# A change to a kernel

A Trainium2 kernel in raw Bass. Each change is traced through the code before it is run; then its result is given, and at the end why.

## The inputs

From the reference program:

~~~python
D_MODEL = 1024
BATCH = 1
SEQ = 2048
DEPTH = 1
CHUNK = 64
NORM_EPS = 1e-6
L2_EPS = 1e-6
CONV_WIDTH = D_MODEL // 2
CONV_K = 3
HGRN_HEADS = 4
HGRN_DK = 128
HGRN_DV = 128
HGRN_WIDTH = HGRN_HEADS * HGRN_DK
GDN_QK_HEADS = 4
GDN_V_HEADS = 8
GDN_DK = 128
GDN_DV = 128
GDN_CONV_K = 4
GDN_QK_WIDTH = GDN_QK_HEADS * GDN_DK
GDN_V_WIDTH = GDN_V_HEADS * GDN_DV
N_BRANCHES = 3
IN_SPLITS = (CONV_WIDTH, CONV_WIDTH, CONV_WIDTH, CONV_WIDTH,
             HGRN_WIDTH, HGRN_WIDTH, HGRN_HEADS * HGRN_DV, HGRN_HEADS * HGRN_DV,
             GDN_QK_WIDTH, GDN_QK_WIDTH, GDN_V_WIDTH, GDN_V_HEADS, GDN_V_HEADS, GDN_V_WIDTH,
             N_BRANCHES * D_MODEL)
IN_COLS = sum(IN_SPLITS)
MIN_F = 1e-30
kernel_name = "hybrid_conv_hgrn2_gdn_gated_merge"
_drawn_inputs = setup_inputs
def setup_inputs(seed: int = 0) -> dict:
    key = jax.random.key(seed)
    ks = jax.random.split(key, 16)
    f32 = jnp.float32
    nrm = lambda k, shape, scale: jax.random.normal(k, shape, f32) * scale
    dt = jnp.exp(jax.random.uniform(ks[7], (DEPTH, GDN_V_HEADS), f32, np.log(1e-3), np.log(1e-1)))
    return {
        "x": nrm(ks[0], (BATCH, SEQ, D_MODEL), 1.0),
        "norm_w": 1.0 + nrm(ks[1], (DEPTH, D_MODEL), 0.02),
        "w_in": nrm(ks[2], (DEPTH, D_MODEL, IN_COLS), D_MODEL ** -0.5),
        "b_gate": nrm(ks[3], (DEPTH, N_BRANCHES * D_MODEL), 0.1),
        "conv_a": nrm(ks[4], (DEPTH, CONV_K, CONV_WIDTH), CONV_K ** -0.5),
        "conv_c": nrm(ks[5], (DEPTH, GDN_CONV_K, 2 * GDN_QK_WIDTH + GDN_V_WIDTH), GDN_CONV_K ** -0.5),
        "a_log": jnp.log(jax.random.uniform(ks[6], (DEPTH, GDN_V_HEADS), f32, 1.0, 16.0)),
        "dt_bias": dt + jnp.log(-jnp.expm1(-dt)),
        "lower_bounds": nrm(ks[8], (DEPTH, HGRN_WIDTH), 0.5),
        "hgrn_norm_w": 1.0 + nrm(ks[9], (DEPTH, HGRN_DV), 0.02),
        "gdn_norm_w": 1.0 + nrm(ks[10], (DEPTH, GDN_DV), 0.02),
        "w_out_a": nrm(ks[11], (DEPTH, CONV_WIDTH, D_MODEL), CONV_WIDTH ** -0.5),
        "w_out_b": nrm(ks[12], (DEPTH, HGRN_HEADS * HGRN_DV, D_MODEL), (HGRN_HEADS * HGRN_DV) ** -0.5),
        "w_out_c": nrm(ks[13], (DEPTH, GDN_V_WIDTH, D_MODEL), GDN_V_WIDTH ** -0.5),
        "w_o": nrm(ks[14], (DEPTH, D_MODEL, D_MODEL), D_MODEL ** -0.5),
        "final_norm_w": 1.0 + nrm(ks[15], (D_MODEL,), 0.02),
    }
def setup_inputs(seed=0):
    import zlib
    import numpy as np
    out = dict(_drawn_inputs(seed))
    spreads = {}
    factors = {'norm_w': 3.089,
     'b_gate': 3.016,
     'hgrn_norm_w': 8.0,
     'gdn_norm_w': 8.0,
     'final_norm_w': 2.861}
    for name, (base, spread) in spreads.items():
        noise = np.random.default_rng([zlib.crc32(name.encode()), seed]).standard_normal(out[name].shape)
        drawn = base * np.exp(spread * noise) if base else spread * noise
        out[name] = __import__('jax').numpy.asarray(drawn.astype(out[name].dtype))
    for name, factor in factors.items():
        out[name] = (out[name] * factor).astype(out[name].dtype)
    return out
~~~

## The kernel

This version passes the check below. Parts that the changes do not touch are left out, as marked.

~~~python
from contextlib import ExitStack
import concourse.bass as bass
from concourse import mybir
F32 = mybir.dt.float32
F32R = mybir.dt.float32r
I32 = mybir.dt.int32
ALU = mybir.AluOpType
ACT = mybir.ActivationFunctionType
P = 128
LEVELS = P.bit_length() - 1
BLK = 512
EPS = 1e-6
# ... lines 13 to 16 left out
SILU_TABLES = "silu_and_others"
# ... lines 18 to 168 left out
def norm_and_transpose(nc, dm, io, keep, h_dram, front):
# ... lines 170 to 177 left out
    with ExitStack() as c:
        sb = lambda n, s, d=F32: c.enter_context(nc.sbuf_tensor(n, s, d))
# ... lines 180 to 202 left out
        raw_of = {P1: B11, P2: B21, P3: B22, P5: B11, P7: B12, P6: B22, P4: B21}
        highs = (P1, P2, P3, P5, P7, P6, P4)
        dve_lows = (P1, P2, P3, P5, P7, P6, P4)
        sums = {P5: 1, P7: 2, P6: 3, P4: 4}
# ... lines 207 to 211 left out
        with nc.Block() as block:
            @block.sync
            def _(sp):
# ... lines 215 to 218 left out
                def store(t):
                    sp.wait_ge(weighed, 2 * t + 2)
                    sp.dma_start(hd[:, :, t * P:(t + 1) * P], ht[:, t % HT, :, :]).then_inc(h_out[t % HT], 16)
# ... lines 222 to 225 left out
                for t in range(2, T):
                    load(t)
                    if t - XIN - 1 >= first:
                        store(t - XIN - 1)
# ... lines 230 to 232 left out
                for t in range(T - XIN - 1, T):
                    store(t)
# ... lines 235 to 244 left out
            def _(act):
# ... lines 246 to 261 left out
                def high(j):
                    if j in sums:
                        act.wait_ge(b_sum, sums[j])
                    else:
                        act.wait_ge(weighed, 2 * (per if j in (P1, P2) else first))
# ... lines 267 to 272 left out
                nc.scalar.preload_act_table_set(TABLES)
                after = {4: [lambda: high(P1)], 5: [lambda: high(P2)], 6: [lambda: keep_small(0)], 8: [lambda: high(P3)],
                         10: [lambda: high(P5), lambda: keep_small(1)], 11: [lambda: high(P7)], 12: [lambda: high(P6)],
                         13: [lambda: high(P4)], 14: [lambda: keep_small(2)]}
# ... lines 277 to 327 left out
            def _(dve):
# ... lines 329 to 344 left out
                def block_sum(j):
                    if j == P5:
                        dve.wait_ge(weighed, 2 * first)
                        dve.wait_ge(summed, first)
                        dve.wait_ge(b_low, dve_lows.index(P1) + 1)
                    elif j == P7:
                        dve.wait_ge(b_sum, sums[P5])
                    elif j == P6:
                        dve.wait_ge(b_low, dve_lows.index(P3) + 1)
                        dve.wait_ge(b_sum, sums[P7])
                    else:
                        dve.wait_ge(b_low, dve_lows.index(P2) + 1)
                        dve.wait_ge(b_sum, sums[P6])
                    of = lambda b: hraw[:, b, :, :]
                    to, a, b = {P5: (B11, B12, B11), P7: (B12, B22, B12), P6: (B22, B22, B11), P4: (B21, B21, B22)}[j]
# ... lines 360 to 369 left out
                after = {5: [lambda: low(P1)], 6: [lambda: low(P2)], 7: [lambda: table(0)], 8: [lambda: block_sum(P5)],
                         9: [lambda: block_sum(P7), lambda: low(P3)], 10: [lambda: block_sum(P6)], 11: [lambda: block_sum(P4), lambda: low(P5)],
                         12: [lambda: table(1), lambda: low(P7)], 13: [lambda: low(P6)], 14: [lambda: low(P4)], 15: [lambda: table(2)]}
# ... lines 373 to 395 left out
P1, P2, P3, P4, P5, P6, P7 = range(7)
# ... lines 397 to 402 left out
def project(nc, dm, io, keep, front, h_dram, s_dram, y_dram, g_dram):
# ... lines 404 to 406 left out
    SB, HK = dm.seq // (2 * BLK), K // 2
    pairs = []
    for sb in range(SB):
        for g in range(groups):
            v = 2 * g
            pairs += [(sb, g, "conv", (dm.c_q + g * P, dm.c_k + g * P), (tiles["q"] + g, tiles["k"] + g), (g, dm.qh + g)),
# ... lines 413 to 419 left out
        for n in range(0, 3 * K, 2):
            pairs.append((sb, n, "gate", (dm.gates + n * P, dm.gates + (n + 1) * P), (n, n + 1), None))
    N = len(pairs)
    assert N % SB == 0
    last_of = [sb * (N // SB) + N // SB - 1 for sb in range(SB)]
    kind = [x[2] for x in pairs]
    def before(p):
        return p - 1 if p > 0 and p - 1 not in last_of else None
    product_no, form_no = {}, {}
    for p in range(N):
        q = before(p)
        for of, j in ((p, P1), (q, P4), (p, P2), (q, P3), (p, P6), (p, P5), (p, P7)):
            if of is not None:
                product_no[of, j] = len(product_no) + 1
        if p in last_of:
            for j in (P4, P3):
                product_no[p, j] = len(product_no) + 1
    for p in range(-1, N):
        for of, j in ((p + 1, P1), (p, P4), (p + 1, P2), (p, P3), (p + 1, P6), (p + 1, P5), (p + 1, P7)):
# ... lines 439 to 462 left out
    with ExitStack() as c:
# ... lines 464 to 467 left out
        wh, wl = (lambda j: front["w0_high"][:] if j == P1 else wh_rest[:, w_at[j], :, :]), (
            lambda j: front["w0_low"][:] if j == P1 else wl_rest[:, w_at[j], :, :])
        w_at = {j: n for n, j in enumerate((P2, P3, P4, P5, P6, P7))}
# ... lines 471 to 491 left out
        s_made = sem("s_made")
        m1_ready, u2_ready, u3_ready = sem("m1_ready"), sem("u2_ready"), sem("u3_ready")
        c11, c22, c12 = sem("c11"), sem("c22"), sem("c12")
        x_act, x_dve = sem("x_act"), sem("x_dve")
        b_high, b_low_pool, b_low_dve, b_sum = sem("b_high"), sem("b_low_pool"), sem("b_low_dve"), sem("b_sum")
        by_act, by_dve, conved, posted = sem("by_act"), sem("by_dve"), sem("conved"), sem("posted")
        exped, ranged, logged, z_silu = sem("exped"), sem("ranged"), sem("logged"), sem("z_silu")
        out_done = front["out_done"]
        keys_in, k1_in, hin_in, zin_in = sem("keys_in"), sem("k1_in"), sem("hin_in"), sem("zin_in")
        nil_made, nil_out, sq_made, sq_sum, rn_made, qk_made, la_made, gb_sum, dec_made, dm_made, kq_made, ak_made, aq_made = (
            sem(n) for n in ("nil_made", "nil_out", "sq_made", "sq_sum", "rn_made", "qk_made", "la_made", "gb_sum", "dec_made", "dm_made",
                             "kq_made", "ak_made", "aq_made"))
        ak_out, x_in, x_set, x_banked, x_step, xi_made, xi_out = (sem(n) for n in ("ak_out", "x_in", "x_set", "x_banked", "x_step", "xi_made", "xi_out"))
        x_steps = 2 * (SUB - 2)
        zeroed, step, masks_set, masks_cut = sem("zeroed"), sem("step"), sem("masks_set"), sem("masks_cut")
        tail_v, tail_a = sem("tail_v"), sem("tail_a")
        half = lambda p, u, k: raw[p % 2][:, u, HK * k:HK * k + HK, :]
        place = lambda p, j: {P1: half(p, 0, 0), P2: half(p, 0, 1), P4: half(p, 1, 1), P5: s1[:], P6: half(p, 0, 0),
                              P7: half(p, 1, 0), P3: half(p, 0, 1)}[j]
        of_unit = lambda p, u, t: craw[:, p % 2, u, 3 + t * BLK:3 + (t + 1) * BLK]
        wide = lambda t: t.rearrange("p (a b) n -> p a (b n)", b=2)
        lows_of = lambda j: bl[:, j, :, :].bitcast(F32)
        b_place = {"b11": work[:], "b12": lows_of(P2), "b22": lows_of(P6), "b21": lows_of(P5), "b21_again": lows_of(P4),
                   "b22_again": lows_of(P3)}
        b_free = {"b12": P2, "b22": P6, "b21": P5, "b21_again": P4, "b22_again": P3}
        b_block = {"b11": (0, 0), "b12": (0, 1), "b22": (1, 1), "b21": (1, 0), "b21_again": (1, 0), "b22_again": (1, 1)}
# ... lines 518 to 524 stand in the diff
        def halves(j):
            return (j[0], slice(HK // 2 * j[1], HK // 2 * (j[1] + 1))) if isinstance(j, tuple) else (j, slice(0, HK))
        def split_parts(j):
            of, k = halves(j)
            if of == P7:
                return t3[:], bh[:, of, k, :], bl[:, of, k, :]
            return form_place[of], wide(bh[:, of, :, :]), wide(bl[:, of, :, :])
        def slot(x):
            return ring[:, ring_no[x] % RING, :]
        def wait_slot(engine, x):
            n = ring_no[x] // RING
            if n > 0:
                engine.wait_ge(out_done[ring_no[x] % RING], 16 * n)
        def wait_c_free(engine, p, u, t):
            if p < 2:
                return
            if kind[p - 2] in ("silu", "gate"):
                if (u, t) != (1, 0):
                    engine.wait_ge(by_act, act_no[p - 2, u, t])
            else:
                engine.wait_ge(posted, posted_of.index(p - 2) + 1)
        begin = N // SB * (SB - 1) + 7 * groups
        assert kind[begin] == "gate" and kind[begin - 1] == "gated" and N - begin == 12
        def x_free(engine, p):
            if p in x_by_act:
                engine.wait_ge(x_act, x_by_act.index(p) + 1)
            else:
                engine.wait_ge(x_dve, x_by_dve.index(p) + 1)
        with nc.Block() as block:
            @block.sync
            def _(sp):
                def load_weights(p):
                    if p >= 2:
                        sp.wait_ge(low, form_no[p - 2, P3])
                    for u in range(2):
                        col = pairs[p][3][u]
                        sp.dma_start(raw[p % 2][:, u, :, :], io["w_in"][0, :, col:col + P].rearrange("(k p) c -> p k c", p=P)
                                     ).then_inc(w_in[p % 2], 16)
                def load_block(sb, n):
                    if n in b_free:
                        sp.wait_ge(prod, product_no[last_of[sb - 1], b_free[n]])
                    else:
                        sp.wait_ge(posted, len([p for p in posted_of if p <= last_of[sb - 1]]))
# ... lines 568 to 570 left out
                def store(x):
                    p, part, t = x
                    sb, g, _, _, to, _ = pairs[p]
                    if made_by_act(x):
                        sp.wait_ge(by_act, act_no[x])
                    else:
                        sp.wait_ge(by_dve, dve_no[x])
                    cut = slice((2 * sb + t) * BLK, (2 * sb + t + 1) * BLK)
                    if kind[p] == "gated":
                        dst = y_dram[g, :, cut]
                    elif kind[p] == "gate":
                        dst = g_dram[to[part], :, cut]
                    elif kind[p] == "forget":
                        dst = s_dram[{"v": to[1], "k": tiles["hk"] + g, "n": tiles["h_neg_g"] + g}[part], :, cut]
                    else:
                        dst = s_dram[to[part], :, cut]
                    sp.dma_start(dst, slot(x)).then_inc(out_done[ring_no[x] % RING], 16)
                def first_keys():
                    sp.wait_ge(posted, posted_of.index(begin - 1) + 1)
                    for r in range(RING):
                        sp.wait_ge(out_done[r], 16 * len([n for n in range(len(results)) if n % RING == r and results[n][0] <= last_of[0]]))
# ... lines 592 to 598 left out
                    sp.wait_ge(ak_made, 2)
                    sp.dma_start(whole_blocks(begun["ak_dram"], V), begun["ak"]).then_inc(ak_out, 16)
                def first_blocks_in():
                    sp.wait_ge(ak_out, 16)
                    sp.wait_ge(prod, product_no[N - 1, P1])
                    sp.dma_start(begun["X"][:], diagonal_blocks(begun["ak_dram"], V)).then_inc(x_in, 16)
                def first_branch_tiles():
                    sp.wait_ge(prod, product_no[N - 1, P2])
                    sp.dma_start(begun["hin"][:, 0, :, :], s_dram[0:5 * dm.hh, :, 0:P].rearrange("t p n -> p t n")).then_inc(hin_in, 16)
                def second_keys():
                    sp.wait_ge(low, form_no[N - 1, P3])
                    sp.dma_start(begun["kin"], s_dram[tiles["q"]:tiles["q"] + 2 * dm.qh, :, P:2 * P].rearrange("t p n -> p t n")).then_inc(k1_in, 16)
                def first_values():
                    at = tiles["q"] + 2 * dm.qh
                    sp.wait_ge(prod, product_no[N - 1, P6])
                    sp.dma_start(begun["zin"][:, 0, :, :], s_dram[at:at + 2 * dm.vh, :, 0:P].rearrange("t p n -> p t n")).then_inc(zin_in, 16)
                def first_inverses_out():
                    sp.wait_ge(nil_out, 32)
                    for k, name in enumerate(("XI", "XT")):
                        sp.wait_ge(xi_made, k + 1)
                        sp.dma_start(diagonal_blocks(begun["inv_dram"][k], V), begun[name][:]).then_inc(xi_out, 16)
                load_weights(1)
                for p in range(N):
                    q = before(p)
                    own = [x for x in results if x[0] == q]
                    first = 2 if q is not None and kind[q] == "forget" else 0
# ... lines 625 to 635 stand in the diff
                            store(x)
                        load_block(sb, "b21_again")
                        store(late[2])
                        load_block(sb, "b22_again")
                        store(late[3])
                        continue
                    for x in own[:first]:
                        store(x)
                    if p + 2 < N:
                        load_weights(p + 2)
                    if p == N - 1:
                        first_blocks_out()
                        for x in own[:2]:
                            store(x)
                        first_blocks_in()
                        first_branch_tiles()
                        store(own[2])
                        second_keys()
                        store(own[3])
                        first_values()
                        first_inverses_out()
                        for x in results:
                            if x[0] == p:
                                store(x)
                        continue
                    for x in own[first:]:
                        store(x)
# ... lines 663 to 672 left out
            def _(pool):
# ... lines 674 to 680 left out
                def token_low(sb, j):
                    exact, high_, low_ = split_parts(j)
                    pool.wait_ge(b_high, len(b_order) * (sb - 1) + b_order.index(j) + 1)
                    nc.gpsimd.tensor_tensor(low_, exact, high_.bitcast(F32), ALU.subtract).then_inc(b_low_pool, 1)
                pool.sem_inc(low, 1)
                for j in (P2, P6, P5, P7):
                    low_part(0, j)
                for p in range(N):
                    for of, j in ((p + 1, P1), (p, P4), (p + 1, P2), (p, P3), (p + 1, P6), (p + 1, P5), (p + 1, P7)):
                        if of < N:
                            low_part(of, j)
                        if p - 1 in last_of and (of, j) == (p + 1, P5):
                            token_low(pairs[p][0], P3)
# ... lines 694 to 697 left out
                pool.wait_ge(low, form_no[N - 1, P3])
                fill_masks(pool, front["masks"], masks_set, masks_cut)
            @block.tensor
            def _(pe):
                def product(p, j, to, opens):
                    pe.wait_ge(low, form_no[p, j])
                    if p - 1 in last_of:
                        sb = pairs[p][0]
                        if sb > 0 and j in pool_lows:
                            pe.wait_ge(b_low_pool, len(pool_lows) * (sb - 1) + pool_lows.index(j) + 1)
                        elif sb > 0:
                            pe.wait_ge(b_low_dve, len(dve_lows) * (sb - 1) + dve_lows.index((P7, 1) if j == P7 else j) + 1)
# ... lines 710 to 714 left out
                def c21(p):
                    pe.wait_ge(u3_ready, p + 1)
                    product(p, P4, X[p % 2], False)
                def c12_last(p):
                    pe.wait_ge(c22, p + 1)
                    product(p, P3, Z[p % 2], False)
# ... lines 721 to 739 left out
                for p in range(N):
# ... lines 741 to 745 left out
                    product(p, P1, X[p % 2], True)
                    if q is not None:
# ... lines 748 to 750 left out
                    product(p, P2, Y[p % 2], True)
                    if q is not None:
                        c12_last(q)
                    pe.wait_ge(m1_ready, p + 1)
                    product(p, P6, X[p % 2], False)
                    if p >= 2:
                        pe.wait_ge(c12, p - 1)
                    product(p, P5, Z[p % 2], True)
                    pe.wait_ge(u2_ready, p + 1)
                    product(p, P7, X[p % 2], False)
                    if p in last_of:
# ... lines 762 to 764 left out
            def _(act):
                fn = nc.scalar.activation
                def high_part(p, j):
                    if p > 0:
                        act.wait_ge(prod, product_no[p - 1, j])
                    if j in (P1, P2, P4):
                        act.wait_ge(w_in[p % 2], 32 * (p // 2) + 32 * (p % 2))
                    else:
                        act.wait_ge(s_made, 4 * p + {P5: 1, P7: 2, P6: 3, P3: 4}[j])
                    fn(wh(j), place(p, j), ACT.Copy).then_inc(high, 1)
                def token_high(sb, j):
                    of, _ = halves(j)
                    exact, high_, _ = split_parts(j)
                    act.wait_ge(prod, product_no[last_of[sb - 1], of])
                    if of in of_block:
                        act.wait_ge(b_in[of_block[of]], 16 * sb)
                    else:
                        act.wait_ge(b_sum, len(sum_order) * (sb - 1) + sum_order.index(j) + 1)
                    fn(high_, exact, ACT.Copy).then_inc(b_high, 1)
                def squash(x, src):
# ... lines 785 to 787 left out
                    else:
                        at = rows["b_gate"] + pairs[x[0]][1] + x[1]
# ... lines 790 to 793 left out
                def from_x(q):
                    act.wait_ge(prod, product_no[q, P4])
# ... lines 796 to 821 left out
                def finish_early(q):
                    if kind[q] == "gate" and kind[q - 1] != "gate":
                        nc.scalar.preload_act_table_set(SIGMOID_TABLES)
# ... lines 825 to 828 left out
                    elif kind[q] == "forget":
                        nc.scalar.preload_act_table_set(TABLES)
# ... lines 831 to 839 left out
                def finish_late(q):
                    if kind[q] == "conv":
                        silu_conv((q, 1, 1))
                    elif kind[q] in ("silu", "gate"):
                        act.wait_ge(c12, q + 1)
                        squash((q, 0, 1), of_unit(q, 0, 1))
                    elif kind[q] == "forget":
                        exp_of(q, 1)
                    elif kind[q] == "gated":
                        silu_z(q, 1)
                def finish_last(q):
                    if kind[q] == "conv":
                        silu_conv((q, 0, 1))
                    elif kind[q] == "forget":
                        logs_of(q, 1)
                        nc.scalar.preload_act_table_set(SILU_TABLES)
# ... lines 856 to 859 left out
                def first_norms():
                    nc.scalar.preload_act_table_set(TABLES)
# ... lines 862 to 867 left out
                    nc.scalar.preload_act_table_set(SIGMOID_TABLES)
                def first_decays_between():
                    nc.scalar.preload_act_table_set(TABLES)
# ... lines 871 to 874 left out
                    nc.scalar.preload_act_table_set(SIGMOID_TABLES)
# ... lines 876 to 886 left out
                for j in (P2, P6, P5, P7):
# ... lines 888 to 893 left out
                fn(z[:, 5, :], z[:, 4, :], ACT.Ln, bias=1.0).then_inc(tail_a, 1)
                nc.scalar.preload_act_table_set(SILU_TABLES)
                for p in range(N):
                    q, more = before(p), p + 1 < N
                    act.wait_ge(prod, product_no[p, P1])
                    if p > 0:
                        act.wait_ge(c11, p)
                    fn(m1[:], X[p % 2][:], ACT.Copy).then_inc(m1_ready, 1)
                    if more:
                        high_part(p + 1, P1)
                    if p in last_of and more:
                        token_high(pairs[p][0] + 1, P1)
                    if q is not None:
                        finish_early(q)
                        if q in x_by_act:
                            from_x(q)
                    high_part(p, P4)
                    if more:
                        high_part(p + 1, P2)
                    high_part(p, P3)
                    after_switch = p - 2 in last_of
                    if q is not None and not after_switch:
                        finish_mid(q)
                    if p in opening:
                        opening[p]()
                    act.wait_ge(prod, product_no[p, P6])
# ... lines 920 to 933 stand in the diff
                    act.wait_ge(prod, product_no[p, P7])
# ... lines 935 to 963 stand in the diff
                chain = [0]
                def link(ins):
                    chain[0] += 1
                    ins.then_inc(step, 1)
                    dve.wait_ge(step, chain[0])
                def token_sum(sb, j):
                    at, of_low = len(sum_order) * (sb - 1), lambda l: len(dve_lows) * (sb - 1) + dve_lows.index(l) + 1
                    of, k = halves(j)
                    if of == P5:
                        dve.wait_ge(b_in["b12"], 16 * sb)
                        dve.wait_ge(b_low_dve, of_low(P1))
                        x = tt(work[:], b_place["b12"], work[:], ALU.subtract)
                    elif of == P7:
                        if k.start == 0:
                            dve.wait_ge(b_in["b22"], 16 * sb)
                        else:
                            dve.wait_ge(b_low_dve, of_low((P7, 0)))
                        x = tt(t3[:], b_place["b22"][:, k, :], b_place["b12"][:, k, :], ALU.subtract)
                    elif of == P6:
                        dve.wait_ge(b_sum, at + sum_order.index(P5) + 1)
                        p = last_of[sb - 1] - 1
                        for x in results:
                            if x[0] == p:
                                dve.wait_ge(by_act, act_no[x])
                        x = tt(t2, wide(b_place["b22"]), wide(work[:]), ALU.subtract)
                    else:
                        dve.wait_ge(b_sum, at + sum_order.index(P6) + 1)
                        dve.wait_ge(b_in["b21_again"], 16 * sb)
                        for r in range(RING):
                            upto = [n for n in range(len(results)) if n % RING == r and results[n][0] <= last_of[sb - 1]]
                            dve.wait_ge(out_done[r], 16 * len(upto))
                        x = tt(wide(ring[:]), wide(b_place["b21_again"]), t2, ALU.subtract)
                    x.then_inc(b_sum, 1)
                def token_low(sb, j):
                    exact, high_, low_ = split_parts(j)
                    dve.wait_ge(b_high, len(b_order) * (sb - 1) + b_order.index(j) + 1)
                    if j in (P2, P6):
                        dve.wait_ge(b_sum, len(sum_order) * (sb - 1) + sum_order.index((P7, 1)) + 1)
                    elif j == P5:
                        dve.wait_ge(b_low_dve, len(dve_lows) * (sb - 1) + dve_lows.index(P2) + 1)
                    tt(low_, exact, high_.bitcast(F32), ALU.subtract).then_inc(b_low_dve, 1)
                def early_sums(p):
                    dve.wait_ge(w_in[p % 2], 32 * (p // 2) + 32 * (p % 2))
                    if p > 0:
                        dve.wait_ge(low, form_no[p - 1, P5])
# ... lines 1009 to 1012 left out
                def second_sum(p):
                    dve.wait_ge(low, form_no[p, P1])
                    tt(half(p, 0, 0), s1[:], half(p, 0, 0), ALU.subtract).then_inc(s_made, 1)
                def fourth_sum(p):
                    dve.wait_ge(low, form_no[p, P2])
                    dve.wait_ge(s_made, 4 * p + 3)
                    tt(half(p, 0, 1), half(p, 0, 1), half(p, 0, 0), ALU.subtract).then_inc(s_made, 1)
                def take_c11(p):
                    dve.wait_ge(prod, product_no[p, P2])
# ... lines 1022 to 1024 left out
                def take_c22(p):
                    dve.wait_ge(prod, product_no[p, P5])
# ... lines 1027 to 1035 left out
                def take_c12(p):
                    dve.wait_ge(prod, product_no[p, P3])
# ... lines 1038 to 1050 left out
                def tail(q, u, t, at):
                    if pairs[q][0] > 0 and t == 0:
                        link(nc.vector.tensor_copy(craw[:, q % 2, u, 0:3], tails[:, at, :]))
                    if pairs[q][0] == 0 and t == 1:
                        link(nc.vector.tensor_copy(tails[:, at, :], craw[:, q % 2, u, 2 * BLK:2 * BLK + 3]))
                def conv(q, u, t):
                    x, at = (q, u, t), pairs[q][5][u]
# ... lines 1058 to 1070 left out
                def forget_range(q, t):
                    e, g = of_unit(q, 0, t), pairs[q][1]
# ... lines 1073 to 1090 left out
                def taps_of(q, t):
                    if t == 0:
                        dve.wait_ge(prod, product_no[q, P4])
# ... lines 1094 to 1101 left out
                    g = pairs[q][1]
# ... lines 1103 to 1106 left out
                def gate_of(q, t):
# ... lines 1108 to 1111 left out
                    if t == 0:
                        dve.wait_ge(prod, product_no[q, P4])
# ... lines 1114 to 1131 left out
                def finish_late(q):
                    if kind[q] == "conv":
                        conv(q, 1, 1)
                        conv(q, 0, 1)
                    elif kind[q] == "forget":
                        forget_scan(q, 0)
                        forget_range(q, 1)
                    elif kind[q] == "taps":
                        taps_of(q, 1)
                    elif kind[q] == "gated":
                        gate_of(q, 1)
# ... lines 1143 to 1176 left out
                def first_an():
                    dve.wait_ge(low, form_no[N - 2, P3])
# ... lines 1179 to 1183 left out
                            tt(two(begun[name], g), free_ap(E[g][:, part, :], 0, [[2 * P, 2], [0, 2], [1, P]]), two(dec0, g), ALU.mult).then_inc(made, 1)
                def first_unit_diagonal():
                    dve.wait_ge(x_in, 16)
                    nc.vector.memset(free_ap(begun["X"][:], 0, [[SUB + 1, SUB]]), 1.0).then_inc(x_set, 1)
                def first_substitution():
                    dve.wait_ge(x_banked, 1)
                    for j in range(SUB - 2, 0, -1):
                        at, n = 2 * (SUB - 2 - j), SUB - 1 - j
                        if at > 0:
                            dve.wait_ge(x_step, at)
                        above, part = free_ap(inverse, j + 1, [[SUB, j], [1, n]]), begun["part"]
                        tt(part[:, 0:j, 0:n], free_ap(begun["X"][:], j, [[SUB, j], [0, n]]), free_ap(inverse, j * SUB + j + 1, [[0, j], [1, n]]),
                           ALU.mult).then_inc(x_step, 1)
                        dve.wait_ge(x_step, at + 1)
                        tt(above, above, part[:, 0:j, 0:n], ALU.add).then_inc(x_step, 1)
                opening = {begin + 1: first_constants, begin + 5: first_keys, begin + 7: first_weighted_decays, N - 1: first_unit_diagonal}
                dve.wait_ge(zeroed, 3)
                early_sums(0)
                decays_begun()
                second_sum(0)
                fourth_sum(0)
                for p in range(N):
                    if p == 1:
                        decays_ended()
                    q, more = before(p), p + 1 < N
                    if q is not None and before(q) is not None:
# ... lines 1210 to 1215 stand in the diff
                        second_sum(p + 1)
                    if not more:
                        first_an()
                    take_c11(p)
                    if p in opening:
                        opening[p]()
                    half_ends, sb = p in last_of and more, pairs[p][0] + 1
                    if half_ends:
                        token_low(sb, P1)
# ... lines 1225 to 1240 stand in the diff
                            finish_last(q)
                        finish_early(p)
                        finish_mid(p)
                        if half_ends:
                            token_sum(sb, (P7, 0))
# ... lines 1246 to 1260 stand in the diff
    tiles, H, Q, V = branch_tiles(dm), dm.hh, dm.qh, dm.vh
    assert H == 4 and Q == 4 and V == 8
    NH, NK, NZ = 5 * H, 2 * Q, 2 * V
    KH, QH, NG, VH, ZH = (tiles[k] for k in ("hk", "hq", "h_neg_g", "hv", "hz"))
    HOP = H * P
    last = P - 1
    win = dm.win
    NB = P // SUB
    hw, begun = keep["head_w"], front["begun"]
    ak_dram, inv_dram = begun["ak_dram"], begun["inv_dram"]
    with ExitStack() as c:
        sb = lambda n, s, d=F32: c.enter_context(nc.sbuf_tensor(n, s, d))
        masks = {**keep["masks"], **front["masks"]}
        hin, zin, kin = begun["hin"], begun["zin"], begun["kin"]
        la_t, db, rn = sb("la_t", [P, 2, V, P], F32R), sb("db", [P, V, P]), sb("rn", [P, 2, Q * P])
        W = sb("W", [P, V, P])
        inputs = sb("inputs", [P, 2, NH + NZ, P])
        col, neg_b = sb("col", [P, 3, win, V]), sb("neg_b", [P, win, V])
        la_parts = sb("la_parts", [P, 2, win, V], F32R)
        ones_r, later_r = sb("ones_r", [P, P], F32R), sb("later_r", [P, P], F32R)
        dec, eg, qkn, pairs = begun["dec"], begun["spare"], begun["qk"], begun["pairs"]
        sq = sb("sq", [P, 2, Q * P])
        ak_odd, aq_odd = sb("ak_odd", [P, V, P]), sb("aq_odd", [P, V, P])
        ak, aq = (lambda v: ak_odd[:] if v % 2 else begun["ak"]), (lambda v: aq_odd[:] if v % 2 else begun["aq"])
        X, XI, XT, part = (begun[n] for n in ("X", "XI", "XT", "part"))
# ... lines 1286 to 1328 left out
        with nc.Block() as block:
            @block.sync
            def _(sp):
# ... lines 1332 to 1343 left out
                def store(w):
                    u = w % 2
                    wait(sp, w, "y_h", 1)
                    sp.dma_start(y_dram[dm.wa:dm.wa + H, :, cut(w)].rearrange("t p n -> p t n"), yh[:, u, :, :]).then_inc(yh_out[u], 16)
                    wait(sp, w, "y_c", 2)
                    sp.dma_start(y_dram[dm.wa + H:dm.wa + H + V, :, cut(w)].rearrange("t p n -> p t n"), yc[:, u, :, :]).then_inc(yc_out[u], 16)
# ... lines 1350 to 1381 left out
                for w in range(win):
# ... lines 1383 to 1386 left out
                    if w > 0:
                        store(w - 1)
# ... lines 1389 to 1394 left out
                store(win - 1)
            @block.gpsimd
            def _(pool):
# ... lines 1398 to 1454 left out
                tt(pairs, keep["ident"][:], masks["upper"][:, 0, :], ALU.add).then_inc(pairs_set, 1)
# ... lines 1456 to 1739 left out
            def _(act):
                nc.scalar.preload_act_table_set(TABLES)
# ... lines 1742 to 1762 left out
                def level_exp(w, l):
                    wait(act, w, "dx_ready", l + 1)
                    more = w + 1 < win
# ... lines 1766 to 1770 left out
                    elif l == 2:
                        wait(act, w + 1, "eg_ready", 2) if more else wait(act, w, "kt_ready", 1)
                    elif l == 3:
                        wait(act, w + 1, "aq_ready", 2) if more else wait(act, w, "res", 8)
                    elif l == 4:
                        wait(act, w + 1, "eg_ready", 1) if more else wait(act, w, "hv_ready", 1)
# ... lines 1777 to 1892 left out
            def _(dve):
# ... lines 1894 to 1952 left out
                def pair_scores(w):
                    wait(dve, w - 1, "m_ho", 1)
                    wait(dve, w, "m_hs", 1)
                    tt(A[:], HB[0][:], free_ap(pairs, 0, [[0, H], [1, P]]), ALU.mult).then_inc(sems["h_pred"], 1)
# ... lines 1957 to 2057 left out
                for w in range(win):
                    v = w + 1
                    more = v < win
# ... lines 2061 to 2067 left out
                    if w > 0:
                        level_32(w)
                        if more:
# ... lines 2071 to 2073 left out
                        if more:
# ... lines 2075 to 2083 left out
                    if more:
                        unit_diagonal(v)
                    level_kq(w, 4)
                    if more:
# ... lines 2088 to 2092 left out
                    if more:
# ... lines 2094 to 2096 left out
                    if more:
                        substitute(v, (8, 7, 6, 5))
                    level_pred(w, 6)
                    if more:
                        substitute(v, (4, 3, 2, 1))
                    weigh_c(w)
                    if more:
# ... lines 2104 to 2106 left out
                    if more:
# ... lines 2108 to 2110 left out
def merge(nc, dm, io, keep, front, lead, y_dram, g_dram, out):
# ... lines 2112 to 2115 left out
    with ExitStack() as c:
        sb = lambda n, s, d=F32: c.enter_context(nc.sbuf_tensor("m_" + n, s, d))
# ... lines 2118 to 2145 left out
        with nc.Block() as block:
            @block.sync
            def _(sp):
# ... lines 2149 to 2168 left out
                def load_x(r):
                    if r >= 2:
                        sp.wait_ge(x_out[r % 2], 16 * (r // 2))
                    else:
                        sp.wait_ge(o_low, D)
                    sp.dma_start(xr[:, r % 2, :], io["x"][0, r * P:(r + 1) * P, :]).then_inc(x_in[r % 2], 16)
                def store(r):
                    sp.wait_ge(out_ready, r + 1)
                    sp.dma_start(out[0, r * P:(r + 1) * P, :], xr[:, r % 2, :]).then_inc(x_out[r % 2], 16)
                load_w(2)
                for u in range(2):
                    sp.wait_ge(yc_out[u], 16 * (R // 2))
                for k in range(2, 4):
                    load_y(0, k)
                load_w(3)
                for u in range(2):
                    sp.wait_ge(yh_out[u], 16 * (T * R // 2))
                    sp.wait_ge(yc_out[u], 16 * (T * R // 2))
                for b in range(3):
                    load_g(0, b)
                for n in range(D * T):
                    tb, d = n // D, n % D
                    opens = d == 0 and tb > 0
                    for i in range(2 if opens else 0, 4):
                        if 4 * (n + 1) + i < UNITS:
                            load_w(4 * (n + 1) + i)
                        if n > 0 and i == 0:
                            load_g(n, 1)
                        if n > 0 and i == 2 and not opens:
                            load_g(n, 2)
                    if n + 1 < D * T:
                        load_g(n + 1, 0)
                    if tb == 0:
                        for k in of_o[d]:
                            load_o(k)
                    if tb == 0 and d == 5:
# ... lines 2205 to 2210 stand in the diff
                            load_g(n + 1, 1)
# ... lines 2212 to 2220 stand in the diff
                            if r + 2 < T * R:
                                load_x(r + 2)
                for s in range(2):
                    sp.wait_ge(x_out[s], 16 * (T * R // 2))
            @block.gpsimd
            def _(pool):
                tt = nc.gpsimd.tensor_tensor
                def y_lows(tb, k):
                    for j in range(2):
                        pool.wait_ge(y_high, 8 * tb + 2 * k + j + 1)
                        cut = slice(4 * k + 2 * j, 4 * k + 2 * j + 2)
                        tt(yl(cut.start, cut.stop), raw(yl(cut.start, cut.stop)), raw(yh[:, cut, :]), ALU.subtract).then_inc(y_low, 1)
                def w_lows(u):
                    pool.wait_ge(w_high, u + 1)
                    tt(wl[:, u % SLOTS, :, :], wraw(u), raw(wh[:, u % SLOTS, :, :]), ALU.subtract).then_inc(w_low, 1)
                def block_start(tb):
                    for k in range(4):
                        if k < SLOTS:
                            w_lows(4 * D * tb + k)
                        y_lows(tb, k)
                for k in range(SLOTS):
                    w_lows(k)
                for tb in range(T):
                    for i in range(SLOTS, 4):
                        w_lows(4 * D * tb + i)
                    for d in range(D):
# ... lines 2247 to 2252 left out
            def _(pe):
                def unit(tb, d, i):
# ... lines 2255 to 2271 left out
                    for a, (w, y) in enumerate(passes):
                        if w is wl:
# ... lines 2274 to 2414 left out
def hybrid_trunk(nc, io, out):
# ... lines 2416 to 2420 left out
    with ExitStack() as c:
        sb = lambda n, s, d=F32: c.enter_context(nc.sbuf_tensor(n, s, d))
# ... lines 2423 to 2435 left out
        with ExitStack() as f:
# ... lines 2437 to 2439 left out
            begun = {"qk": work[:, 0:2, :], "spare": heads(work[:, 2:4, :]), "dec": heads(t3[:]), "later": fresh[:, 0:P], "pairs": fresh[:, P:2 * P],
                     "ak": raw0[:, 0, :, :], "aq": raw0[:, 1, :, :], "kin": raw1[:, 1, :, :],
                     "zin": at("zin", [P, 2, 2 * dm.vh, P], base + P6 * form),
                     "hin": at("hin", [P, 2, 5 * dm.hh, P], base + (7 + P1) * form),
                     **{n: at(n, [dm.vh * P // SUB, SUB, SUB], base + P1 * form + 4 * SUB * SUB * i) for i, n in enumerate(("X", "XI", "XT", "part"))},
# ... lines 2445 to 2477 left out
~~~

## The check

Each version is built for the chip and then run in the instruction-level simulator with its race detector on. The run must end, and the outputs must be finite and agree with the reference within bounds. A version can fail by a data race, a semaphore race, a deadlock, NaN or inf, wrong values, a read of memory that it has not written, or a refusal by the build. The simulator fills memory that was never written with NaN and refuses most reads of bytes that still belong to an earlier tile.

## Change 1, to the kernel above

~~~diff
--- before.py
+++ after.py
@@ -518,7 +518,7 @@
         t2 = craw[:, 0, :, 3:3 + 2 * BLK]
         form_place = {P1: wide(work[:]), P5: wide(work[:]), P2: wide(lows_of(P5)), P6: t2, P4: wide(ring[:]), P3: wide(lows_of(P3))}
         of_block = {P1: "b11", P2: "b21", P3: "b22_again"}
-        b_order = (P1, P5, (P7, 0), P6, P2, (P7, 1), P4, P3)
+        b_order = (P1, P5, (P7, 0), P2, P6, (P7, 1), P4, P3)
         sum_order = (P5, (P7, 0), P6, (P7, 1), P4)
         pool_lows, dve_lows = (P3,), (P1, (P7, 0), P2, P6, P5, (P7, 1), P4)
         assert all((p - 1) % 2 == 0 and kind[p] == kind[p - 1] == "gate" for p in last_of)
@@ -625,11 +625,12 @@
                     if p in last_of and p + 1 < N:
                         sb, late = pairs[p][0] + 1, [x for x in results if x[0] == p]
                         load_block(sb, "b11")
-                        for x in own[:-1]:
+                        for x in own[:2]:
                             store(x)
                         load_block(sb, "b12")
+                        store(own[2])
                         load_block(sb, "b22")
-                        store(own[-1])
+                        store(own[3])
                         load_block(sb, "b21")
                         load_weights(p + 2)
                         for x in late[:2]:
@@ -920,14 +921,13 @@
                     if p >= 2:
                         act.wait_ge(c12, p - 1)
                     fn(u2[:, p % 2, :], X[p % 2][:], ACT.Copy).then_inc(u2_ready, 1)
+                    if p - 1 in last_of:
+                        token_high(pairs[p][0], P4)
                     if more:
                         high_part(p + 1, P6)
                     if after_switch:
                         finish_mid(q)
-                    if p - 1 in last_of:
-                        token_high(pairs[p][0], P4)
-                        token_high(pairs[p][0], P3)
-                    if q is not None:
+                    if q is not None and not after_switch:
                         finish_late(q)
                     if more:
                         high_part(p + 1, P5)
@@ -935,29 +935,29 @@
                     if p > 0:
                         act.wait_ge(c22, p)
                     fn(u3[:], X[p % 2][:], ACT.Copy).then_inc(u3_ready, 1)
+                    if p - 1 in last_of:
+                        token_high(pairs[p][0], P3)
+                        nc.scalar.preload_act_table_set(SILU_TABLES)
+                    if after_switch:
+                        finish_late(q)
                     if not more:
                         first_inverses()
                     if p in last_of and more:
-                        token_high(pairs[p][0] + 1, P5)
+                        for j in (P5, (P7, 0), P2, P6):
+                            token_high(pairs[p][0] + 1, j)
                     if more:
                         high_part(p + 1, P7)
                     if q is not None:
                         finish_last(q)
                     if p in last_of:
+                        if more:
+                            token_high(pairs[p][0] + 1, (P7, 1))
                         finish_early(p)
-                        if more:
-                            token_high(pairs[p][0] + 1, (P7, 0))
                         if p in x_by_act:
                             from_x(p)
                         finish_mid(p)
-                        if more:
-                            token_high(pairs[p][0] + 1, P6)
-                            token_high(pairs[p][0] + 1, P2)
-                            token_high(pairs[p][0] + 1, (P7, 1))
                         finish_late(p)
                         finish_last(p)
-                        if more:
-                            nc.scalar.preload_act_table_set(SILU_TABLES)
             @block.vector
             def _(dve):
                 tt, ts, stt = nc.vector.tensor_tensor, nc.vector.tensor_scalar, nc.vector.scalar_tensor_tensor
@@ -1210,6 +1210,8 @@
                         finish_last(before(q))
                     if more:
                         early_sums(p + 1)
+                    if p - 1 in last_of:
+                        token_low(pairs[p][0], P4)
                     if q is not None:
                         finish_early(q)
                     if more:
@@ -1225,16 +1227,14 @@
                     if q is not None:
                         finish_mid(q)
                         take_c12(q)
+                    if half_ends:
+                        token_sum(sb, P5)
                     if more:
                         fourth_sum(p + 1)
                     if not more:
                         first_substitution()
-                    if half_ends:
-                        token_sum(sb, P5)
                     if q is not None:
                         finish_late(q)
-                    if p - 1 in last_of:
-                        token_low(pairs[p][0], P4)
                     take_c22(p)
                     if p in last_of:
                         if q is not None:
@@ -1246,15 +1246,15 @@
                             token_sum(sb, P6)
                             token_low(sb, (P7, 0))
                             token_sum(sb, (P7, 1))
+                            token_low(sb, P2)
+                            token_low(sb, P6)
                         take_c12(p)
                         finish_late(p)
                         finish_last(p)
                         if half_ends:
-                            token_low(sb, P2)
-                            token_low(sb, P6)
                             token_low(sb, P5)
+                            token_low(sb, (P7, 1))
                             token_sum(sb, P4)
-                            token_low(sb, (P7, 1))
         nc.clear_and_free_semaphores(own_sems)
         nc.all_engine_barrier()
 def recur(nc, dm, io, keep, front, lead, s_dram, y_dram):
@@ -2205,6 +2205,9 @@
                         fnw = io["final_norm_w"]
                         sp.dma_start(fw[:], bass.AP(fnw.tensor, 0, [[0, P], [1, dm.d]])).then_inc(fw_in, 16)
                     if d == D - 1:
+                        if tb == 0:
+                            for r in range(2):
+                                load_x(r)
                         if tb + 1 < T:
                             for k in range(4):
                                 load_y(tb + 1, k)
@@ -2212,9 +2215,6 @@
                             load_g(n + 1, 2)
                             for i in range(2):
                                 load_w(4 * (n + 2) + i)
-                        if tb == 0:
-                            for r in range(2):
-                                load_x(r)
                         for t in range(R):
                             r = tb * R + t
                             store(r)
~~~

### Trace

1. Hunks, in order.
 - `b_order`: P2 and P6 swap, so `b_high` counts become P1=1, P5=2, (P7,0)=3, P2=4, P6=5, (P7,1)=6, P4=7, P3=8.
 - Sync queue at a half's end: `b12` is loaded after `own[:2]`, `b22` after `own[2]`, `b21` after `own[3]`.
 - Activation: `token_high` P4 moves directly behind `u2`; P3 behind `u3`; the SILU preload moves there; `finish_late` moves behind `u3` when `after_switch`.
 - Activation at the half's end: P5, (P7,0), P2, P6 come before `high_part(p + 1, P7)`, and (P7,1) before `finish_early(p)`.
 - Vector: `token_low` P4 moves before `take_c11`; `token_sum` P5 moves before `fourth_sum`; P2 and P6 lows move before `take_c12(p)`; the (P7,1) low moves before `token_sum` P4.
 - `merge`: the first two `load_x` calls precede the next block's `load_y` calls and the loads behind them.

 Below, L = last_of[0] = N/2-1, s = L+1, sb = 1, q = L-1.

2. Do the counts match the issue order? Activation issues P1, P5, (P7,0), P2, P6, (P7,1) in trip L, then P4 and P3 in trip s. That is the new `b_order`. Vector lows run P1, (P7,0), P2, P6, P5, (P7,1), then P4 in trip s, exactly `dve_lows`. Sums run P5, (P7,0), P6, (P7,1), P4, exactly `sum_order`. Each counter is raised by one engine, in list order, so indices and values agree.

3. Trip L, first possible cycle: Activation stops at `token_high(1, P5)`, needing `b_sum` 1. `token_sum` P5 needs `b_in["b12"]` and low P1. The b12 load waits for `prod` of (L,P2) and follows stores of `own[:2]`. Low P1 needs `b_high` 1, issued early in the trip. Vector runs `take_c12(q)` before this sum, so Activation's `finish_late(q)`, waiting on `c12` q+1, can proceed. The delayed `fourth_sum(s)` feeds `s_made` 4s+4, used only by `high_part(s, P3)` in trip s. `high_part(s, P6)` needs 4s+3, from `second_sum(s)`, which is earlier. No cycle here.

4. Does the four-token loop on Activation wait on something later on Activation? (P7,0) needs `b_sum` 2, and `prod` of (L,P7), already awaited. Its Vector sum lies behind `take_c22(L)`, which needs `prod` of (L,P5), and behind Vector's `finish_early(L)` and `finish_mid(L)`. `u3_ready` is raised before the loop, so the tensor queue can do `c21`; highs for (s,P1) and (L,P4) are already issued, so Pool reaches those lows too.

 P2 needs `b21`, which follows `store(own[3])`. P6 needs `b_sum` 3, whose Vector sum waits `by_act` for every result of q. `finish_late(q)` holds `squash((q, 0, 1))` and precedes the loop; `wait_c_free` shows C12 as one of the gate results. Could `finish_last(q)`, now after P6, produce another? Its printed branches are conv and forget; lines 856 to 859 are left out. The gate results fit early, `from_x` and late, with C12 the last product, so no printed line makes a cycle.

5. (P7,1): `token_high` now comes before Activation's `finish_early(L)`. The Vector sum needs low (P7,0), which needs `b_high` 3; both precede it. Vector then performs lows P2 and P6, which need `b_high` 4 and 5, already issued by Activation, and `b_sum` 4. None needs `c12` of L, so moving them ahead of `take_c12(L)` closes no loop. `finish_late(L)` on Activation can still obtain `c12` afterwards. `token_sum` P4 then waits on `out_done` for all results up to L; sync stores `late` independently.

6. Buffers at the half's end.
 - `work`: `token_sum` P5 overwrites b11 only after low P1, which follows high P1.
 - `bl[P2]` holds b12. Low P2 overwrites it after `b_sum` of (P7,1), the last b12 reader.
 - `bl[P6]` holds b22 and has the same guard.
 - `bl[P5]` holds b21. Low P5 waits for low P2, and that waited for high P2, so both readers are done.
 - `t3`: the second half of P7 overwrites it after low (P7,0), which followed its high. Low (P7,1) moving before sum P4 reads `t3` with `b_high` 6; sum P4 touches ring, `t2` and b21_again, hence no overlap.
 - `t2` is craw of even trips, free after q's `by_act`. High P6 reads it, low P6 waits on `b_high` 5, sum P4 reads it last before trip s.

7. Trip s: low P4 now blocks Vector before `take_c11(s)`. It needs `b_high` 7, issued behind `u2` of s. Does `u2` need any later Vector instruction of trip s? `u2` needs `prod` of (s,P6) and `c12` of s-1, i.e. `take_c12(s-2)`. P6 needs m1, Pool's low for (s,P6), and `b_low_dve` for P6: both lows are from trip L. m1 needs `c11` s, from `take_c11(L)`. `high_part(s, P3)` needs `s_made` 4s+4, from trip L.

 `high_part(s + 1, P6)` needs `second_sum(s + 1)`, which lies behind low P4 on Vector; but the change issues `token_high` P4 before it. The order that would hang is thereby avoided. `early_sums(s+1)` needs weights loaded in trip L.

8. `token_high` P3 behind `u3` in trip s: Pool's `token_low` P3 follows its (s+1,P5) low, whose high Activation issues before waiting on `prod` of (s,P7). Product (s,P7) needs Pool's low from the previous trip and `u2_ready`, not the P3 token. Product (s,P3) with `b_low_pool` comes in trip s+1. No cycle.

9. Ring after low P4: results of s are made from trip s+1 on. `token_high` P4 precedes Activation's own ring writes. Low P4 precedes Vector's `take_c11(s)`, which supplies the data for the new results, so an Activation write to ring lies behind it. This margin grew against the old place.

10. Tables and `finish_late`: between the half's end and the new SILU preload, Activation runs only `ACT.Copy`; the Trainium skill (ScalarE activation LUTs) puts copy in every set. The preload precedes trip s+1, where SILU is first used. In trip s+1, `finish_late(s)` waits behind `u3`: `u3` needs `c22` s+1, i.e. `take_c22(s)`, and `prod` of (s+1,P7). `high_part(s+2, P5)` needs `early_sums(s+2)`, early on Vector. Nothing there needs the late silu.

11. `merge`: `load_x(0)` and `load_x(1)` wait `o_low` D before the next `load_y`, `load_g`, `load_w`. All `load_o` calls for d up to D-1 precede it in sync. If the maker of the last o low sat behind next-block inputs, sync would stall; those lines are left out. First-block output rows need all of w_o, so its lows belong to block 0. The guard on `xr` is unchanged.

12. Weighing: counts agree on three counters, every overwritten buffer keeps a semaphore chain, and each moved wait points back to earlier work. The riskiest new access is low P4 in front of `take_c11(s)`, closed by `token_high(pairs[p][0], P4)` standing before `high_part(p + 1, P6)`. Residual doubt is a hang through left-out lines: `finish_last(q)` and the makers of `o_low`. The forecast is a pass.

Verdict before the run: it passes the check (chance of passing: 77 in 100).

### Result

The version passed the check. It also gave the right result on a Trainium2 chip.

## Why change 1 passed

A near version deadlocked:

~~~text
DeadlockException: Deadlock detected!
simulate(): machine quiescent with 20 timeline(s) still parked — deadlock:
  core 0 I-1196: parked on SemWait { wait: SyncWait { sync_type: semaphore, id: 142, ant_name: Some("p_low"), wait_mode: sem_ge_imm, wait_value: Some(296), wait_reg: None }, receive_overhead_ns: 0 }
  core 0 I-12342: parked on SemWait { wait: SyncWait { sync_type: semaphore, id: 144, ant_name: Some("p_s_made"), wait_mode: sem_ge_imm, wait_value: Some(167), wait_reg: None }, receive_overhead_ns: 8 }
[cut]
~~~

From that version to this one:

~~~diff
--- before.py
+++ after.py
@@ -922,10 +922,10 @@
                         act.wait_ge(c12, p - 1)
                     fn(u2[:, p % 2, :], X[p % 2][:], ACT.Copy).then_inc(u2_ready, 1)
+                    if p - 1 in last_of:
+                        token_high(pairs[p][0], P4)
                     if more:
                         high_part(p + 1, P6)
                     if after_switch:
                         finish_mid(q)
-                    if p - 1 in last_of:
-                        token_high(pairs[p][0], P4)
                     if q is not None and not after_switch:
                         finish_late(q)
@@ -2206,4 +2206,7 @@
                         sp.dma_start(fw[:], bass.AP(fnw.tensor, 0, [[0, P], [1, dm.d]])).then_inc(fw_in, 16)
                     if d == D - 1:
+                        if tb == 0:
+                            for r in range(2):
+                                load_x(r)
                         if tb + 1 < T:
                             for k in range(4):
@@ -2213,7 +2216,4 @@
                             for i in range(2):
                                 load_w(4 * (n + 2) + i)
-                        if tb == 0:
-                            for r in range(2):
-                                load_x(r)
                         for t in range(R):
                             r = tb * R + t
~~~

The place most easily broken is trip s, the first of the second half. `token_low(pairs[p][0], P4)` now stands on the Vector queue before `second_sum(p + 1)`, and it waits for `b_high` 7, which `token_high(pairs[p][0], P4)` raises on Activation. `high_part(p + 1, P6)` waits for `s_made` 4(p+1)+3, the increment of that same `second_sum(p + 1)`. So Activation must issue `token_high` P4 before `high_part(p + 1, P6)`, and this version does.

The near version had the two lines the other way round. Each half has 7·4 + 12 = 40 trips, so s = 40, and `high_part(41, P6)` waits for 4·41 + 3 = 167, the printed `p_s_made` wait. Activation was held there, in front of the `token_high` that Vector needed. That Vector was parked on `b_high` is likely; the cut message does not show it. The `p_low` 296 wait is likely sync's `load_weights(43)`, held downstream.

With the order right, `token_high` P4 needs only `b_sum`, made in the trip before, and `prod` of the half's end. The rule comes from the code: both queues take these waits in program order, so each wait's producer must not stand behind a wait on the other queue's later work.

The trace in hindsight. Step 7 decided it: it set low P4 in front of `take_c11(s)` against `second_sum(s + 1)` and named the order that would hang, which the near version then showed at `p_s_made` 167. Step 12 named the same access as the riskiest. Steps 4 and 11 left doubts over left-out lines, `finish_last(q)` and the makers of `o_low`; the passing run settles both as no deadlock, and step 11's remark on w_o was inference.

To carry over. When a wait moves earlier on one engine's queue, find the increment it needs on the other queue, and check that nothing in front of that increment waits for work now behind the moved wait.
